# Dense feed-forward of the even layer: finer PSUM hand-over between up and down projections, and an early split of the first hidden tiles

A Trainium2 kernel in raw Bass, reviewed for correctness before it was run.

## The reference

~~~python
import jax
import jax.numpy as jnp
from jax import lax
import numpy as np
D_MODEL = 1024
BATCH = 1
SEQ = 256
DEPTH = 2
GRID_W = 64
CTX_LEN = 256
CHUNK = 128
ROWS_PER_CHUNK = CHUNK // GRID_W
A_GROUPS = 4
A_DIM = 128
A_WIDTH = A_GROUPS * A_DIM
B_HEADS = 4
B_DIM = 128
B_WIDTH = B_HEADS * B_DIM
MIX_WIDTH = A_WIDTH + B_WIDTH
REC_HEADS = 8
REC_DK = 128
REC_DV = 128
REC_WIDTH = REC_HEADS * REC_DV
SCAN_CHUNK = 64
D_FF = 2816
N_EXPERTS = 8
TOP_K = 2
D_EXPERT = 3584
EPS = 1e-6
F_FLOOR = 1e-30
kernel_name = 'hybrid_fourier_gmlp_hgrn2_moe_dit'
def rmsnorm(x, gain):
    xf = x.astype(jnp.float32)
    y = xf * lax.rsqrt(jnp.mean(xf * xf, axis=-1, keepdims=True) + EPS)
    return (y * gain.astype(jnp.float32)).astype(x.dtype)
def ada_mod(cond, w, b):
    m = jax.nn.silu(cond) @ w + b
    return jnp.split(m[..., None, :], 6, axis=-1)
def modulate(h, shift, scale):
    return h * (1.0 + scale) + shift
def even_mixer(h, w_in, gmlp_w, gmlp_b, w_out, n_chunks):
    bsz, t, _ = h.shape
    p = h @ w_in
    a = p[..., :A_WIDTH].reshape(bsz, t, A_GROUPS, A_DIM)
    uv = jax.nn.gelu(p[..., A_WIDTH:], approximate=False).reshape(bsz, t, 2, B_HEADS, B_DIM)
    u, v = uv[:, :, 0], uv[:, :, 1]
    ya = jnp.real(jnp.fft.fft2(a.astype(jnp.float32), axes=(1, 3), norm='ortho'))
    vf = v.astype(jnp.float32)
    vn = (vf - jnp.mean(vf, axis=-1, keepdims=True)) * lax.rsqrt(jnp.var(vf, axis=-1, keepdims=True) + EPS)
    vn = vn.reshape(bsz, n_chunks, CHUNK, B_HEADS, B_DIM)
    z = jnp.einsum('hts,bnshc->bnthc', gmlp_w.astype(jnp.float32), vn) + gmlp_b.astype(jnp.float32).T[:, :, None]
    yb = u.astype(jnp.float32) * z.reshape(bsz, t, B_HEADS, B_DIM)
    y = jnp.concatenate([ya.reshape(bsz, t, A_WIDTH), yb.reshape(bsz, t, B_WIDTH)], axis=-1)
    return y.astype(h.dtype) @ w_out
def split_heads(a):
    return a.reshape(a.shape[0], a.shape[1], REC_HEADS, -1)
def hgrn_gates(z, lb):
    lb = lb.reshape(REC_HEADS, REC_DK)
    f = lb + (1.0 - lb) * jax.nn.sigmoid(z)
    log_f = jnp.log(jnp.maximum(f, F_FLOOR))
    k = (1.0 - lb) * jax.nn.sigmoid(-z)
    return k, log_f
def rec_query_gate(p):
    q = jax.nn.silu(split_heads(p[..., :REC_WIDTH].astype(jnp.float32))) * REC_DK ** -0.5
    g = p[..., REC_WIDTH:2 * REC_WIDTH]
    return q, g
def rec_state_inputs(p_state, lb_fwd, lb_bwd):
    zf, zb, i = [split_heads(a.astype(jnp.float32)) for a in jnp.split(p_state, 3, axis=-1)]
    return i, hgrn_gates(zf, lb_fwd), hgrn_gates(zb, lb_bwd)
def gla_scan(q, k, v, log_f, s0):
    bsz, t, nh, _ = q.shape
    nc = t // SCAN_CHUNK
    def chunks(a):
        return a.reshape(bsz, nc, SCAN_CHUNK, nh, a.shape[-1]).transpose(1, 0, 3, 2, 4)
    lower = jnp.tril(jnp.ones((SCAN_CHUNK, SCAN_CHUNK), dtype=bool))[:, :, None]
    def step(s, blk):
        qc, kc, vc, gc = blk
        b = jnp.cumsum(gc, axis=2)
        diff = b[:, :, :, None, :] - b[:, :, None, :, :]
        decay = jnp.where(lower, jnp.exp(jnp.where(lower, diff, 0.0)), 0.0)
        scores = jnp.einsum('bhtd,bhsd,bhtsd->bhts', qc, kc, decay)
        o = scores @ vc + jnp.einsum('bhtd,bhde->bhte', qc * jnp.exp(b), s)
        b_end = b[:, :, -1:, :]
        s_new = jnp.exp(b_end[:, :, 0, :, None]) * s + jnp.einsum('bhsd,bhse->bhde', kc * jnp.exp(b_end - b), vc)
        return s_new, o
    s_fin, o = lax.scan(step, s0, (chunks(q), chunks(k), chunks(v), chunks(log_f)))
    return o.transpose(1, 0, 3, 2, 4).reshape(bsz, t, nh, -1), s_fin
def gla_final_state(k, v, log_f):
    b = jnp.cumsum(log_f, axis=1)
    return jnp.einsum('bthd,bthe->bhde', k * jnp.exp(b[:, -1:] - b), v)
def flip(a):
    return jnp.flip(a, axis=1)
def bidir_scan(q, i, fwd, bwd, s_fwd, s_bwd):
    o_f, sf_out = gla_scan(q, fwd[0], i, fwd[1], s_fwd)
    o_b, sb_out = gla_scan(flip(q), flip(bwd[0]), flip(i), flip(bwd[1]), s_bwd)
    return o_f + flip(o_b), sf_out, sb_out
def rec_output(o, g, gain, w_out, dtype):
    bsz, t = o.shape[:2]
    y = rmsnorm(o, gain.reshape(REC_HEADS, REC_DV)) * jax.nn.silu(split_heads(g.astype(jnp.float32)))
    return y.reshape(bsz, t, REC_WIDTH).astype(dtype) @ w_out
def swiglu(h, w1, w3, w2):
    return (jax.nn.silu(h @ w1) * (h @ w3)) @ w2
def moe_swiglu(h, router_w, w1, w3, w2):
    logits = (h @ router_w).astype(jnp.float32)
    top_v, top_i = lax.top_k(logits, TOP_K)
    top_p = jax.nn.softmax(top_v, axis=-1)
    comb = jnp.sum(jax.nn.one_hot(top_i, N_EXPERTS, dtype=jnp.float32) * top_p[..., None], axis=-2).astype(h.dtype)
    y = jnp.zeros_like(h)
    for e in range(N_EXPERTS):
        y = y + comb[..., e:e + 1] * swiglu(h, w1[e], w3[e], w2[e])
    return y
def setup_inputs(seed: int = 0) -> dict:
    key = jax.random.key(seed)
    ks = jax.random.split(key, 24)
    n_even = (DEPTH + 1) // 2
    n_odd = DEPTH // 2
    def nrm(k, shape, scale):
        return jax.random.normal(k, shape, jnp.float32) * scale
    def gain(k, shape, noise=0.02):
        return 1.0 + nrm(k, shape, noise)
    return {
        'x': nrm(ks[0], (BATCH, SEQ, D_MODEL), 1.0),
        'c': nrm(ks[1], (BATCH, D_MODEL), 1.0),
        'ctx': nrm(ks[2], (BATCH, CTX_LEN, D_MODEL), 1.0),
        'c_ctx': nrm(ks[3], (D_MODEL,), 1.0),
        'w_ada': nrm(ks[4], (DEPTH, D_MODEL, 6 * D_MODEL), 0.5 * D_MODEL ** -0.5),
        'b_ada': nrm(ks[5], (DEPTH, 6 * D_MODEL), 0.02),
        'norm_mix': gain(ks[6], (DEPTH, D_MODEL)),
        'norm_ffn': gain(ks[7], (DEPTH, D_MODEL)),
        'norm_out': gain(ks[8], (D_MODEL,)),
        'w_in_even': nrm(ks[9], (n_even, D_MODEL, A_WIDTH + 2 * B_WIDTH), D_MODEL ** -0.5),
        'gmlp_w': nrm(ks[10], (n_even, B_HEADS, CHUNK, CHUNK), 0.5 * CHUNK ** -0.5),
        'gmlp_b': gain(ks[11], (n_even, B_HEADS, CHUNK)),
        'w_out_even': nrm(ks[12], (n_even, MIX_WIDTH, D_MODEL), MIX_WIDTH ** -0.5),
        'w_in_odd': nrm(ks[13], (n_odd, D_MODEL, 5 * REC_WIDTH), D_MODEL ** -0.5),
        'rec_lb': gain(ks[14], (n_odd, 2, REC_WIDTH), 0.1),
        'rec_norm': gain(ks[15], (n_odd, REC_WIDTH)),
        'w_out_odd': nrm(ks[16], (n_odd, REC_WIDTH, D_MODEL), REC_WIDTH ** -0.5),
        'ffn_w1': nrm(ks[17], (n_even, D_MODEL, D_FF), D_MODEL ** -0.5),
        'ffn_w3': nrm(ks[18], (n_even, D_MODEL, D_FF), D_MODEL ** -0.5),
        'ffn_w2': nrm(ks[19], (n_even, D_FF, D_MODEL), D_FF ** -0.5),
        'router_w': nrm(ks[20], (n_odd, D_MODEL, N_EXPERTS), D_MODEL ** -0.5),
        'moe_w1': nrm(ks[21], (n_odd, N_EXPERTS, D_MODEL, D_EXPERT), D_MODEL ** -0.5),
        'moe_w3': nrm(ks[22], (n_odd, N_EXPERTS, D_MODEL, D_EXPERT), D_MODEL ** -0.5),
        'moe_w2': nrm(ks[23], (n_odd, N_EXPERTS, D_EXPERT, D_MODEL), D_EXPERT ** -0.5),
    }
def reference(x, c, ctx, c_ctx, w_ada, b_ada, norm_mix, norm_ffn, norm_out,
              w_in_even, gmlp_w, gmlp_b, w_out_even,
              w_in_odd, rec_lb, rec_norm, w_out_odd,
              ffn_w1, ffn_w3, ffn_w2, router_w, moe_w1, moe_w3, moe_w2):
    bsz, n_lat, _ = x.shape
    rows = n_lat // GRID_W
    lat_chunks = rows // ROWS_PER_CHUNK
    ctx_chunks = ctx.shape[1] // CHUNK
    lb_soft = jax.nn.softmax(rec_lb.astype(jnp.float32), axis=0)
    lower_bounds = jnp.clip(jnp.cumsum(lb_soft, axis=0) - lb_soft[:1], 0.0, 1.0)
    zero_state = jnp.zeros((bsz, REC_HEADS, REC_DK, REC_DV), jnp.float32)
    xc = ctx
    for layer in range(DEPTH):
        last = layer == DEPTH - 1
        j = layer // 2
        sh_m, sc_m, g_m, sh_f, sc_f, g_f = ada_mod(c, w_ada[layer], b_ada[layer])
        sh_mc, sc_mc, g_mc, sh_fc, sc_fc, g_fc = ada_mod(c_ctx, w_ada[layer], b_ada[layer])
        h = modulate(rmsnorm(x, norm_mix[layer]), sh_m, sc_m)
        if layer % 2 == 0:
            y = even_mixer(h, w_in_even[j], gmlp_w[j], gmlp_b[j], w_out_even[j], lat_chunks)
            if not last:
                hc = modulate(rmsnorm(xc, norm_mix[layer]), sh_mc, sc_mc)
                xc = xc + g_mc * even_mixer(hc, w_in_even[j], gmlp_w[j], gmlp_b[j], w_out_even[j], ctx_chunks)
            x = x + g_m * y
        else:
            lb_f, lb_b = lower_bounds[j, 0], lower_bounds[j, 1]
            w_in = w_in_odd[j]
            hc = modulate(rmsnorm(xc, norm_mix[layer]), sh_mc, sc_mc)
            if last:
                ic, fwc, bwc = rec_state_inputs(hc @ w_in[:, 2 * REC_WIDTH:], lb_f, lb_b)
                s_f = gla_final_state(fwc[0], ic, fwc[1])
                s_b = gla_final_state(flip(bwc[0]), flip(ic), flip(bwc[1]))
            else:
                pc = hc @ w_in
                qc, gc = rec_query_gate(pc)
                ic, fwc, bwc = rec_state_inputs(pc[..., 2 * REC_WIDTH:], lb_f, lb_b)
                oc, s_f, s_b = bidir_scan(qc, ic, fwc, bwc, zero_state, zero_state)
                xc = xc + g_mc * rec_output(oc, gc, rec_norm[j], w_out_odd[j], xc.dtype)
            p = h @ w_in
            q, g = rec_query_gate(p)
            i, fw, bw = rec_state_inputs(p[..., 2 * REC_WIDTH:], lb_f, lb_b)
            o, _, _ = bidir_scan(q, i, fw, bw, s_f, s_b)
            x = x + g_m * rec_output(o, g, rec_norm[j], w_out_odd[j], x.dtype)
        hf = modulate(rmsnorm(x, norm_ffn[layer]), sh_f, sc_f)
        if layer % 2 == 0:
            x = x + g_f * swiglu(hf, ffn_w1[j], ffn_w3[j], ffn_w2[j])
            if not last:
                hfc = modulate(rmsnorm(xc, norm_ffn[layer]), sh_fc, sc_fc)
                xc = xc + g_fc * swiglu(hfc, ffn_w1[j], ffn_w3[j], ffn_w2[j])
        else:
            x = x + g_f * moe_swiglu(hf, router_w[j], moe_w1[j], moe_w3[j], moe_w2[j])
            if not last:
                hfc = modulate(rmsnorm(xc, norm_ffn[layer]), sh_fc, sc_fc)
                xc = xc + g_fc * moe_swiglu(hfc, router_w[j], moe_w1[j], moe_w3[j], moe_w2[j])
    return rmsnorm(x, norm_out)
_drawn_inputs = setup_inputs
def setup_inputs(seed=0):
    import zlib
    import numpy as np
    out = dict(_drawn_inputs(seed))
    spreads = {}
    factors = {'ctx': 8.0,
     'c_ctx': 8.0,
     'norm_mix': 6.547,
     'norm_ffn': 10.754,
     'norm_out': 9.193,
     'gmlp_b': 6.526,
     'rec_norm': 25.106}
    for name, (base, spread) in spreads.items():
        noise = np.random.default_rng([zlib.crc32(name.encode()), seed]).standard_normal(out[name].shape)
        drawn = base * np.exp(spread * noise) if base else spread * noise
        out[name] = jnp.asarray(drawn.astype(out[name].dtype))
    for name, factor in factors.items():
        out[name] = (out[name] * factor).astype(out[name].dtype)
    return out
~~~

## The kernel before

This version passed the check below.

Parts that the change does not touch are left out, as marked.

~~~python
from contextlib import ExitStack
import numpy as np
import concourse.bass as bass
from concourse import mybir
F32 = mybir.dt.float32
F32R = mybir.dt.float32r
U8 = mybir.dt.uint8
U32 = mybir.dt.uint32
I32 = mybir.dt.int32
ALU = mybir.AluOpType
ACT = mybir.ActivationFunctionType
AX = mybir.AxisListType
P = 128
D = 1024
KT = D // P
N_LAT = 256
N_CTX = 256
NT = N_LAT + N_CTX
TT = NT // P
LT = N_LAT // P
A_G = 4
B_H = 4
HEADS = 8
HG = 2
NG = HEADS // HG
G_UNITS = 10
R_W = HEADS * P
D_FF = 2816
N_EXP = 8
D_EXP = 3584
EPS = 1e-6
F_FLOOR = 1e-30
LN_FLOOR = float(np.log(F_FLOOR))
LN_MAX = 43.0
BANK = 512
UNIT = 1024
R = 6
LEAD = 5
FF_COLS = 256
FF_IT = D_FF // FF_COLS
FF_HALF = [(0, 6), (6, FF_IT - 6)]
CB = D_EXP // BANK
EXP_KT = D_EXP // P
UP_UNITS = CB * 8
EXP_UNITS = UP_UNITS + EXP_KT
U_ADA_A = 0
U_IN_EVEN = U_ADA_A + 16
U_ADA_C = U_IN_EVEN + 12
U_OUT_EVEN = U_ADA_C + 8
U_ADA_E = U_OUT_EVEN + 8
U_FFN = U_ADA_E + 24
U_ADA_G = U_FFN + FF_IT * 6
U_IN_ODD = U_ADA_G + 48
U_OUT_ODD = U_IN_ODD + 40
U_MOE = U_OUT_ODD + 8
C_ID, C_ONE, C_IOTA, C_TRI, C_SEL = 0, 128, 256, 384, 512
C_RES = 514
DFT_CS, DFT_CT, DFT_ST = 0, 256, 768
C_DFT = 1280
LEVELS = [64, 32, 16, 8, 4, 2, 1]
C_MASK = len(LEVELS) * P
V_C, V_CC, V_NMIX, V_NFFN, V_NOUT, V_LB, V_RNORM, V_ROWS = 0, 8, 16, 32, 48, 56, 72, 80
SH_M, SC_M, G_M, SH_F, SC_F, G_F = range(6)
ARENA = 14336
X_ROWS = 0
M_A, M_U, M_V, M_ACS, M_GW, M_DFT, M_TMP = 0, 2048, 4096, 6144, 10240, 10752, 12032
MASK_F = 4096
VEC_ROWS, B_ROWS = 12544, 12672
ADA_ROW = 13312
RESID_AT = [0, 0, 16, 24, 32]
NORM_AT = [6144, 8192, 8192, 8192, 8192]
F_HID, F_SIL = 0, 6144
G_LAT = HG * N_LAT
R_KF, R_LF, R_KB, R_LB, R_V, R_T, R_Q, R_G = (G_LAT * k for k in (0, 2, 4, 6, 8, 10, 12, 13))
R_SET = 14 * G_LAT
X_ACC, X_HID, X_SIL, X_Y, X_OUT = 0, 2048, 2560, 3072, 4096
SLOTS = 128
N_OVER = 2 * N_LAT // (SLOTS + 1)
TURNS = N_EXP + N_OVER
T_TURNS, T_OVER, T_EXPERT = 0, 1, 2
O_SEL, O_ORDER, O_PICK, O_TMP = 0, 8, 16, 16 + 8 * N_OVER
# ... lines 82 to 105 left out
def build(nc, x, c, ctx_in, c_ctx, w_ada, b_ada, norm_mix, norm_ffn, norm_out, w_in_even, gmlp_wt, gmlp_b,
# ... lines 107 to 109 left out
    with es:
        def sb(name, shape, dt=F32):
            return es.enter_context(nc.sbuf_tensor(name, shape, dt))
        def sem(name):
            return es.enter_context(nc.semaphore(name))
# ... lines 115 to 155 left out
        ps = es.enter_context(nc.psum_tensor("ps", [P, 8, BANK], F32))
# ... lines 157 to 339 left out
        def _(pe):
# ... lines 341 to 358 left out
            def ada_block(n, u, bank, plus=0):
                b = n % 2
                for k in range(4):
                    hi, lo = unit(u + k, plus)
                    for kk in range(2):
# ... lines 364 to 367 left out
                        m = pe.matmul(ps[:, bank + b, :], st, lo[:, kk * BANK:(kk + 1) * BANK],
                                      start=False, stop=(kt == KT - 1))
                    m.then_inc(pe_used, 1)
            def ada_blocks(n0, count, u, bank):
                for n in range(n0, n0 + count):
                    if n - n0 >= 2:
# ... lines 374 to 378 left out
            def norm_sum(n, width):
                if 0 < n < 4:
                    pe.wait_ge(resid, RESID_AT[n] + (4 if n < 3 else KT))
                for kt in range(KT):
                    pe.wait_ge(sq_done, KT * n + kt + 1)
# ... lines 384 to 403 left out
            for blk, bank in ((0, 0), (1, 4)):
                for k in range(4):
                    hi, lo = unit(u)
                    for kk in range(2):
# ... lines 408 to 410 left out
                        for n in range(4):
                            a, b = kk * BANK + n * P, kk * BANK + (n + 1) * P
                            m = three(ps[:, bank + n, :], hi[:, a:b], lo[:, a:b], hh(kt), hl(kt), kt == 0, kt == KT - 1)
                    m.then_inc(pe_used, 1)
                    u += 1
            pe.wait_ge(a_out, 4)
            for k in range(4):
                hi, lo = unit(u)
                for kk in range(2):
                    kt = 2 * k + kk
                    for t in range(TT):
                        a, b = t * P, (t + 1) * P
                        m = three(ps[:, t, :], hh(kt, a, b), hl(kt, a, b), hi[:, kk * BANK:(kk + 1) * BANK],
                                  lo[:, kk * BANK:(kk + 1) * BANK], kt == 0, kt == KT - 1)
                m.then_inc(pe_used, 1)
                u += 1
            pe.wait_ge(u_out, 4)
# ... lines 428 to 458 left out
                                  ar(M_GW + h * P, P), start=(t == 0), stop=False, skip_group_check=True)
                    m = pe.matmul(ps[:, 4 + h, t * P:(t + 1) * P], con[32:33, C_ONE:C_ONE + P],
                                  gb_row[:, h * P:(h + 1) * P], start=False, stop=(t == TT - 1),
                                  skip_group_check=True)
                m.then_inc(y_mm, 1)
            u = U_OUT_EVEN
            for blk in range(2):
                bank = 4 * blk
                for k in range(4):
                    hi, lo = unit(u)
                    for kk in range(2):
                        kt = 2 * k + kk
                        if blk == 0:
                            pe.wait_ge(ylo_done, kt + 1 if kt >= 4 else 4)
                        else:
                            pe.wait_ge(ylo_done, 8)
                        for n in range(4):
                            a, b = kk * BANK + n * P, kk * BANK + (n + 1) * P
                            m = three(ps[:, bank + n, :], hi[:, a:b], lo[:, a:b], hh(kt), hl(kt), kt == 0, kt == KT - 1)
                    m.then_inc(pe_used, 1)
                    u += 1
            norm_sum(1, NT)
            pe.wait_ge(resid, 8)
            with pe.Fori(0, 2) as j:
                for n in range(3):
                    ada_block(n, U_ADA_E + 4 * n, 0, plus=j * 12)
                    ada_sel_mm(n, 0, j * 3 + 6 + n)
            u = U_FFN
            for half, (first, count) in enumerate(FF_HALF):
                for it in range(first, first + count):
                    bank = 4 * (it % 2)
                    if it == 0:
                        pe.wait_ge(ada_done, 12)
                    if it == first and half == 1:
                        pe.wait_ge(resid, 16)
                    elif it - first >= 2:
                        pe.wait_ge(hid_done, it - 1)
                    for w in range(2):
                        for k in range(2):
                            hi, lo = unit(u)
                            for kk in range(4):
                                kt = 4 * k + kk
                                if it == 0 and w == 0:
                                    pe.wait_ge(h_done, KT + kt + 1)
                                for n in range(2):
                                    a, b = kk * FF_COLS + n * P, kk * FF_COLS + (n + 1) * P
                                    m = three(ps[:, bank + 2 * w + n, :], hi[:, a:b], lo[:, a:b], hh(kt), hl(kt),
                                              kt == 0, kt == KT - 1)
                            m.then_inc(pe_used, 1)
                            u += 1
                pe.wait_ge(hid_done, first + count)
                for f in range(2 * count):
                    pe.wait_ge(hidlo, 2 * first + f + 1)
                    hi, lo = unit(u)
                    sl = f % 6 * NT
                    for n in range(KT):
                        m = three(ps[:, n, :], hi[:, n * P:(n + 1) * P], lo[:, n * P:(n + 1) * P],
                                  s_hi[:, sl:sl + NT], s_lo[:, sl:sl + NT], f == 0, f == 2 * count - 1)
                    m.then_inc(pe_used, 1)
                    u += 1
            norm_sum(2, NT)
            pe.wait_ge(resid, 24)
            with pe.Fori(0, 4) as j:
                for n in range(3):
                    ada_block(n, U_ADA_G + 4 * n, 0, plus=j * 12)
                    ada_sel_mm(n, 0, j * 3 + 12 + n)
            def project(g, k):
                part, half = k // 2, k % 2
                if half == 0:
                    if part == 0 and g > 0:
                        pe.wait_ge(v_rdy, g)
                    if part == 1 and g > 0:
                        pe.wait_ge(g_rdy, g)
                    if part == 2:
                        pe.wait_ge(z_out, 2 * g + 1)
                    if part == 3:
                        pe.wait_ge(z_out, 2 * g + 2)
                hi, lo = unit(U_IN_ODD + G_UNITS * g + k)
                for kk in range(4):
                    kt = 4 * half + kk
                    if g == 0 and part == 0:
                        pe.wait_ge(h_done, 2 * KT + kt + 1)
                    if part == 2:
                        for t in range(TT):
                            a, b, c = t * P, (t + 1) * P, kk * HG * P
                            m = three(ps[:, t // 2, t % 2 * 256:t % 2 * 256 + 256], hh(kt, a, b), hl(kt, a, b),
                                      hi[:, c:c + HG * P], lo[:, c:c + HG * P], kt == 0 and t % 2 == 0,
                                      kt == KT - 1 and t % 2 == 1, skip_group_check=True)
                        continue
                    for n in range(HG):
# ... lines 549 to 552 left out
                        else:
                            m = three(ps[:, part - 1, n * 256:(n + 1) * 256], hi[:, a:b], lo[:, a:b],
                                      hh(kt, 0, N_LAT), hl(kt, 0, N_LAT), kt == 0 and n == 0,
                                      kt == KT - 1 and n == HG - 1, skip_group_check=True)
                m.then_inc(pe_used, 1)
            def out_odd(k, blk):
                hi, lo = unit(U_OUT_ODD + 2 * k + blk)
# ... lines 560 to 562 left out
                for kk in range(2):
                    kt = 2 * k + kk
                    for n in range(4):
                        a, b = kk * BANK + n * P, kk * BANK + (n + 1) * P
                        dst = ps[:, 2 * blk + n // 2, n % 2 * 256:n % 2 * 256 + 256]
                        m = three(dst, hi[:, a:b], lo[:, a:b], s_hi[:, kt * N_LAT:(kt + 1) * N_LAT],
                                  s_lo[:, kt * N_LAT:(kt + 1) * N_LAT], kt == 0 and n % 2 == 0,
                                  kt == KT - 1 and n % 2 == 1, skip_group_check=True)
                m.then_inc(pe_used, 1)
            def level(g, n):
                pe.wait_ge(l_mul, len(LEVELS) * g + n + 1)
# ... lines 574 to 708 left out
            def turn_hidden(i, cb):
# ... lines 710 to 716 left out
                m.then_inc(et_mm, 1)
            def scatter(i, half):
                pe.wait_ge(ey_lo, i * 2 + (half + 1))
                if half == 0:
                    pe.wait_ge(sp_rdy, i + 1)
# ... lines 722 to 733 left out
            with pe.Fori(0, n_turns) as i:
# ... lines 735 to 737 left out
                for cb in range(CB):
# ... lines 739 to 741 left out
                    for w in range(2):
                        for k in range(4):
                            hi, lo = unit(U_MOE + v, past)
                            for kk in range(2):
                                kt = 2 * k + kk
                                g = slice(2048 + kt * P, 2048 + (kt + 1) * P)
                                m = three(ps[:, bank + w, :], s_hi[:, g], s_lo[:, g], hi[:, kk * BANK:(kk + 1) * BANK],
                                          lo[:, kk * BANK:(kk + 1) * BANK], kt == 0, kt == KT - 1)
                            m.then_inc(pe_used, 1)
                            v += 1
                            if v == 8:
# ... lines 753 to 765 left out
                for kt in range(EXP_KT):
# ... lines 767 to 769 left out
                    for n in range(2):
                        m = three(ps[:, 4 + n, :], h_hi[:, kt * P:(kt + 1) * P], h_lo[:, kt * P:(kt + 1) * P],
                                  hi[:, n * BANK:(n + 1) * BANK], lo[:, n * BANK:(n + 1) * BANK],
                                  kt == 0, kt == EXP_KT - 1)
                    m.then_inc(pe_used, 1)
                    v += 1
                    if kt == 3:
# ... lines 777 to 790 left out
        def _(pool):
# ... lines 792 to 795 left out
            def level_sub(g, n):
# ... lines 797 to 811 left out
                pool.tensor_tensor(queries[:, :, :, 0:hs], ref_b, lbk[:, :, :, 0:hs], ALU.subtract)
                pool.tensor_tensor(queries[:, :, :, hs:], lf[:, :, :, hs:], ref_f, ALU.subtract).then_inc(l_sub, 1)
            def gate_add(p, d):
                t, lfl = gate_temp(p, d), ar(base(p) + (R_LF, R_LB)[d], HG * NT)
# ... lines 816 to 827 left out
        def _(act):
            split = [0]
            def hi(u, turn=0, per=0):
                act.wait_ge(raw_in[slot(u)], turn * (per // R * 16) + 16 * fills(u))
                if per or u >= R:
                    act.wait_ge(pe_used, turn * per + (u - R + 1))
                act.activation(w_hi[:, slot(u), :], raw[:, slot(u), :], ACT.Copy).then_inc(hi_done, 1)
            def split_to(n):
                while split[0] < n:
                    hi(split[0])
                    split[0] += 1
            def ada_rows(n, bank):
                act.wait_ge(pe_used, 4 * (n + 1) if n < 4 else U_ADA_C + 4 * (n - 3))
                if n >= 2:
                    act.wait_ge(ada_sel, n - 1)
                act.activation(ar(ADA_ROW + n % 2 * BANK, BANK)[0:4, :], ps[0:4, bank + n % 2, :],
                               ACT.Copy).then_inc(ada_row, 1)
            def squares(n, width):
                for kt in range(KT):
                    if n > 0:
                        act.wait_ge(resid, RESID_AT[n] + kt + 1)
                    if n > 0 or kt >= 2:
                        act.wait_ge(sq_mm, KT * n + kt - 1)
# ... lines 851 to 856 left out
            def norm_hi(n, width):
                for kt in range(KT):
                    act.wait_ge(h32_done, KT * n + kt + 1)
                    act.activation(hh(kt, 0, width), ar(NORM_AT[n] + (3 + kt % 4) * NT, width),
                                   ACT.Copy).then_inc(hhi_done, 1)
            act.wait_ge(vec_out, 2)
            act.activation(sil[:, :], vT[:, V_C:V_C + 16], ACT.Silu).then_inc(silu_c, 1)
            act.wait_ge(silu_c, 1)
            cv = cond[:, 0:KT * 4].rearrange("p (k s) -> p s k", s=4)
            for s in range(2):
                act.activation(cv[:, s, :], sil[:, s * KT:(s + 1) * KT], ACT.Copy).then_inc(cond_hi, 1)
            act.wait_ge(lb_dif, 1)
            act.activation(lb[:, :], lb[:, :], ACT.Exp).then_inc(lb_exp, 1)
            split_to(R - 1)
            for kt in range(KT):
                act.wait_ge(x_tr, kt + 1)
                act.activation(xT[:, kt, :], ps[:, (1 + kt) % 8, :], ACT.Copy).then_inc(x_out, 1)
            act.wait_ge(x_out, 8)
            squares(0, NT)
# ... lines 876 to 880 left out
            split_to(U_IN_EVEN + 8 + LEAD)
            act.wait_ge(pe_used, U_IN_EVEN + 8)
            for n in range(4):
                act.activation(ar(M_U + n * NT, NT), ps[:, 4 + n, :], ACT.Gelu).then_inc(u_out, 1)
            split_to(U_IN_EVEN + 12 + LEAD)
            act.wait_ge(pe_used, U_IN_EVEN + 12)
            act.wait_ge(mask_rdy, 1)
            for n in range(4):
                act.activation(ar(M_V + n * BANK, BANK), ps[:, n, :], ACT.Gelu).then_inc(v_out, 1)
            for n in range(4, 6):
                split_to(U_ADA_C + 4 * (n - 3) + LEAD)
                ada_rows(n, 4)
            act.wait_ge(lnv, 1)
            act.activation(rs[:, :], rs[:, :], ACT.Sqrt).then_inc(lns, 1)
            for n in range(8):
                act.wait_ge(dft_mm, n + 1)
                g, tp = n // 2, n % 2
                acs = ar(M_ACS, TT * A_G * 256).rearrange("p (t g c) -> p t g c", t=TT, g=A_G)
                act.activation(acs[:, 2 * tp:2 * tp + 2, g, :], ps[:, n, :].rearrange("p (t c) -> p t c", t=2),
                               ACT.Copy).then_inc(dft_out, 1)
            for g in range(4):
                act.wait_ge(y_mm, g + 1)
                act.activation(hh(g), ps[:, g, :], ACT.Copy).then_inc(yhi_done, 1)
            for h in range(4):
                act.wait_ge(y32_done, h + 1)
                act.activation(hh(4 + h), ar(M_TMP + h % 2 * NT, NT), ACT.Copy).then_inc(yhi_done, 1)
            split_to(U_OUT_EVEN + 8 + LEAD)
            squares(1, NT)
            norm_std(1, NT)
            with act.Fori(0, 2) as j:
                for n in range(3):
                    for k in range(4):
                        hi(U_ADA_E + LEAD + 4 * n + k, j, 12)
                    act.wait_ge(pe_used, j * 12 + (U_ADA_E + 4 * (n + 1)))
                    act.wait_ge(ada_sel, j * 3 + (6 + n))
                    act.activation(ar(ADA_ROW + n % 2 * BANK, BANK)[0:4, :], ps[0:4, n % 2, :],
                                   ACT.Copy).then_inc(ada_row, 1)
            split[0] = U_FFN + LEAD
            norm_hi(1, NT)
            u = U_FFN
            for first, count in FF_HALF:
                for it in range(first, first + count):
                    u += 4
                    split_to(u + LEAD)
                    act.wait_ge(pe_used, u)
                    if it >= 2:
                        act.wait_ge(hid_done, it - 1)
                    act.activation(ar(F_SIL + it % 2 * 1024, 1024), ps[:, 4 * (it % 2):4 * (it % 2) + 2, :],
                                   ACT.Silu).then_inc(up_silu, 1)
                act.wait_ge(hid_done, first + count)
                for f in range(2 * count):
                    fg = 2 * first + f
                    if f >= 6:
                        act.wait_ge(pe_used, u + f - 6 + 1)
                    act.activation(s_hi[:, f % 6 * NT:(f % 6 + 1) * NT], ar(F_HID + f * NT, NT),
                                   ACT.Copy).then_inc(hidhi, 1)
                    split_to(u + f + LEAD)
                u += 2 * count
            split_to(U_ADA_G + LEAD)
            squares(2, NT)
            norm_std(2, NT)
            with act.Fori(0, 4) as j:
                for n in range(3):
                    for k in range(4):
                        hi(U_ADA_G + LEAD + 4 * n + k, j, 12)
                    act.wait_ge(pe_used, j * 12 + (U_ADA_G + 4 * (n + 1)))
                    act.wait_ge(ada_sel, j * 3 + (12 + n))
                    act.activation(ar(ADA_ROW + n % 2 * BANK, BANK)[0:4, :], ps[0:4, n % 2, :],
                                   ACT.Copy).then_inc(ada_row, 1)
            split[0] = U_IN_ODD + LEAD
            norm_hi(2, NT)
            def gate_soft(p):
                for d in range(2):
                    act.wait_ge(z_abs, 2 * p + d + 1)
                    act.activation(gate_temp(p, d), gate_temp(p, d), ACT.Exp).then_inc(z_exp, 1)
                for d in range(2):
                    act.wait_ge(z_exp, 2 * p + d + 1)
                    act.activation(gate_temp(p, d), gate_temp(p, d), ACT.Ln, bias=1.0).then_inc(soft_rdy, 1)
            def gate_k(p, d):
                act.wait_ge(soft_out, 2 * p + d + 1)
                kk = ar(base(p) + (R_KF, R_KB)[d], HG * NT)
                act.activation(kk, kk, ACT.Exp, scale=-1.0).then_inc(k_exp, 1)
            def gate_bound(p):
                for d in range(2):
                    act.wait_ge(s_cut, 2 * p + d + 1)
                    act.activation(gate_temp(p, d), gate_temp(p, d), ACT.Exp, scale=-1.0).then_inc(s_inv, 1)
                for d in range(2):
                    act.wait_ge(s_inv, 2 * p + d + 1)
                    for h in range(HG):
# ... lines 970 to 1012 left out
            for g in range(-1, NG + 1):
                p, rec, end, proj = g + 1, 0 <= g < NG, g > 0, g < NG - 1
                for k in range(G_UNITS):
# ... lines 1016 to 1019 left out
                    if k == 1 and rec:
                        act.wait_ge(pe_used, U_IN_ODD + G_UNITS * (g + 1))
                        act.activation(ar(base(g) + R_Q, G_LAT), ps[:, 2, :], ACT.Silu).then_inc(q_rdy, 1)
                        act.activation(ar(base(g) + R_G, G_LAT), ps[:, 3, :], ACT.Silu).then_inc(g_rdy, 1)
# ... lines 1024 to 1036 left out
                    if k == 4 and end:
                        for h in range(HG):
                            n = (g - 1) * HG + h
                            act.wait_ge(r32_done, n + 1)
                            act.activation(s_hi[:, n * N_LAT:(n + 1) * N_LAT],
                                           temp_lat(g - 1, 1, 0)[:, h, :], ACT.Copy).then_inc(rhi_done, 1)
                    if k == 5 and proj:
                        gate_soft(p)
                    if k == 6 and proj:
                        act.wait_ge(pe_used, U_IN_ODD + G_UNITS * p + 6)
                        act.activation(ar(base(p) + R_V, TT * HG * P), ps[:, 0:2, :], ACT.Copy).then_inc(v_rdy, 1)
                    if k == 7 and proj:
                        gate_bound(p)
# ... lines 1050 to 1057 left out
            act.wait_ge(rt_in, 16)
            act.activation(rt_hi[:, :], rt32[:, :], ACT.Copy).then_inc(rt_hid, 1)
            act.wait_ge(rt_dif, 1)
            act.activation(route[:, :, 50:51], route[:, :, 50:51], ACT.Exp).then_inc(rt_exp, 1)
            n = 0
            for part in (s_hi, s_lo):
                for t in range(LT):
                    for kq in range(2):
                        act.wait_ge(tk_mm, n + 1)
                        act.activation(part[:, t * D + kq * BANK:t * D + (kq + 1) * BANK], ps[:, 4 + n % 4, :],
                                       ACT.Copy).then_inc(tk_out, 1)
                        n += 1
            act.wait_ge(routed, 1)
            n_turns = act.value_load(trips[0:1, 0:1], min_val=N_EXP, max_val=TURNS)
            def gather_hi(k):
                act.wait_ge(ga_mm, k)
                act.activation(s_hi[:, 2048:3072], ps[:, 0:2, :], ACT.Copy).then_inc(ga_hi, 1)
            def out_hi(i):
                act.wait_ge(ey32, i + 1)
                for half in range(2):
                    act.activation(y_parts(half)[0], ar(X_Y + half * BANK, BANK), ACT.Copy).then_inc(ey_hi, 1)
            gather_hi(1)
            with act.Fori(0, n_turns) as i:
                def turned_hi(cb):
                    act.wait_ge(et_mm, i * CB + (cb + 1))
                    act.activation(h_hi[:, cb * BANK:(cb + 1) * BANK], ps[:, 6, :], ACT.Copy).then_inc(et_hi, 1)
                for v in range(EXP_UNITS):
                    hi(U_MOE + LEAD + v, i, EXP_UNITS)
                    if v == 2:
                        out_hi(i)
                    if v % 8 == 0 and 8 <= v <= UP_UNITS:
                        act.wait_ge(pe_used, i * EXP_UNITS + (U_MOE + v))
                        act.activation(ar(X_SIL, BANK), ps[:, 2 * ((v // 8 - 1) % 2), :], ACT.Silu).then_inc(eu_silu, 1)
                    if v % 8 == 4 and 12 <= v <= UP_UNITS + 4:
# ... lines 1092 to 1095 left out
            for kt in range(KT):
                act.wait_ge(resid, 32 + kt + 1)
                act.wait_ge(sq_mm, KT * 4 + kt - 1)
                act.activation(ar(NORM_AT[4] + kt % 2 * NT, N_LAT), xT[:, kt, 0:N_LAT], ACT.Square).then_inc(sq_done, 1)
# ... lines 1100 to 1106 left out
        def _(dve):
# ... lines 1108 to 1113 left out
            def lo(u, plus=0):
                dve.wait_ge(hi_done, plus + (u + 1))
                dve.tensor_tensor(w_lo[:, slot(u), :], raw[:, slot(u), :], w_hi[:, slot(u), :].bitcast(F32),
                                  ALU.subtract).then_inc(lo_done, 1)
            def split_to(n):
                while split[0] < n:
# ... lines 1120 to 1131 left out
            def norm_dve(n, width, layer, gain, sh, sc, streams):
# ... lines 1133 to 1138 left out
                def lo_h(kt):
                    dve.wait_ge(hhi_done, KT * n + kt + 1)
                    dve.tensor_tensor(hl(kt, 0, width), ar(base + (3 + kt % 4) * NT, width),
                                      hh(kt, 0, width).bitcast(F32), ALU.subtract).then_inc(h_done, 1)
                for kt in range(KT):
                    if kt >= 2:
# ... lines 1145 to 1156 left out
            def add_resid(kt, src, layer, gate, streams):
                for s in range(streams):
                    a, b = s * N_LAT, (s + 1) * N_LAT
                    m = dve.scalar_tensor_tensor(xT[:, kt, a:b], src[:, a:b],
                                                 adaT[:, layer, gate * KT + kt, s:s + 1], xT[:, kt, a:b],
                                                 ALU.mult, ALU.add)
                m.then_inc(resid, 1)
            dve.wait_ge(con_in, 16)
            dve.memset(cond[:, KT * 4:].bitcast(F32), 0.0).then_inc(vec_out, 1)
# ... lines 1166 to 1176 left out
            lbv = vT[:, V_LB:V_LB + 16]
            dve.tensor_tensor(lb[:, :], lbv, lbv, ALU.subtract).then_inc(lb_dif, 1)
            dve.wait_ge(lb_exp, 1)
            link(dve.reciprocal(lb1[:, :], lb[:, :]))
# ... lines 1181 to 1191 left out
            split_to(U_IN_EVEN + 4 + LEAD)
            dve.wait_ge(pe_used, U_IN_EVEN + 4)
            for n in range(4):
                dve.tensor_copy(ar(M_A + n * NT, NT), ps[:, n, :]).then_inc(a_out, 1)
# ... lines 1196 to 1206 left out
                split_to(U_ADA_C + 4 * (n - 3) + LEAD)
                ada_cols(n, 4, 0, slice(4 * n, 4 * n + 4), n + 1)
            dve.wait_ge(lns, 1)
            link(dve.reciprocal(rs[:, :], rs[:, :]))
            for k in range(16):
                vt = ar(M_V + k * P, P)
                dve.tensor_scalar(vt, vt, mv[:, k, 0:1], rs[:, k:k + 1], ALU.subtract, ALU.mult).then_inc(ln_done, 1)
            for g in range(4):
                dve.wait_ge(yhi_done, g + 1)
                dve.tensor_tensor(hl(g), ps[:, g, :], hh(g).bitcast(F32), ALU.subtract).then_inc(ylo_done, 1)
            for h in range(4):
                dve.wait_ge(y_mm, 4 + h + 1)
                if h >= 2:
                    dve.wait_ge(ylo_done, 4 + h - 1)
                dve.tensor_tensor(ar(M_TMP + h % 2 * NT, NT), ps[:, 4 + h, :], ar(M_U + h * NT, NT),
                                  ALU.mult).then_inc(y32_done, 1)
                dve.wait_ge(yhi_done, 4 + h + 1)
                dve.tensor_tensor(hl(4 + h), ar(M_TMP + h % 2 * NT, NT), hh(4 + h).bitcast(F32),
                                  ALU.subtract).then_inc(ylo_done, 1)
            for blk in range(2):
                split_to(U_OUT_EVEN + 4 * blk + 4 + LEAD)
                dve.wait_ge(pe_used, U_OUT_EVEN + 4 * (blk + 1))
                for n in range(4):
                    add_resid(4 * blk + n, ps[:, 4 * blk + n, :], 0, G_M, 2)
            norm_var(1, NT)
            with dve.Fori(0, 2) as j:
                for n in range(3):
                    for k in range(4):
                        lo(U_ADA_E + LEAD + 4 * n + k, plus=j * 12)
                    ada_cols(n, 0, 0, bass.ds(j * 12 + (24 + 4 * n), 4), j * 3 + (7 + n))
            split[0] = U_FFN + LEAD
            dve.wait_ge(ada_done, 12)
            norm_dve(1, NT, 0, V_NFFN, SH_F, SC_F, 2)
            u = U_FFN
            for half, (first, count) in enumerate(FF_HALF):
                for it in range(first, first + count):
                    u += 4
                    split_to(u + LEAD)
                    dve.wait_ge(up_silu, it + 1)
                    f = it - first
                    dve.tensor_tensor(ar(F_HID + f * 1024, 1024).rearrange("p (b t) -> p b t", b=2),
                                      ps[:, 4 * (it % 2) + 2:4 * (it % 2) + 4, :],
                                      ar(F_SIL + it % 2 * 1024, 1024).rearrange("p (b t) -> p b t", b=2),
                                      ALU.mult).then_inc(hid_done, 1)
                for f in range(2 * count):
                    dve.wait_ge(hidhi, 2 * first + f + 1)
                    sl = slice(f % 6 * NT, (f % 6 + 1) * NT)
                    dve.tensor_tensor(s_lo[:, sl], ar(F_HID + f * NT, NT), s_hi[:, sl].bitcast(F32),
                                      ALU.subtract).then_inc(hidlo, 1)
                    split_to(u + f + LEAD)
                u += 2 * count
                split_to(u + LEAD)
                dve.wait_ge(pe_used, u)
                for n in range(KT):
                    add_resid(n, ps[:, n, :], 0, G_F, 2)
            norm_var(2, NT)
            with dve.Fori(0, 4) as j:
                for n in range(3):
                    for k in range(4):
                        lo(U_ADA_G + LEAD + 4 * n + k, plus=j * 12)
                    ada_cols(n, 0, 1, bass.ds(j * 12 + 4 * n, 4), j * 3 + (13 + n))
            split[0] = U_IN_ODD + LEAD
            dve.wait_ge(ada_done, 24)
            norm_dve(2, NT, 1, V_NMIX, SH_M, SC_M, 2)
            def gate_out(p, d):
                dve.wait_ge(pe_used, U_IN_ODD + G_UNITS * p + 2 * d + 2)
                if d == 0 and p >= 2:
                    dve.wait_ge(o_mm, p - 1)
                if d == 1 and p > 0:
                    dve.wait_ge(gates, 2 * p)
                if d == 0 and p >= 2:
                    dve.wait_ge(rlo_done, (p - 1) * HG)
                z = ar(base(p) + (R_LF, R_LB)[d], HG * NT)
                dve.tensor_scalar(z.rearrange("p (h t) -> p h t", h=HG), ps[:, 2 * d:2 * d + 2, :], LN_FLOOR, None,
                                  ALU.max).then_inc(z_out, 1)
                dve.wait_ge(z_out, 2 * p + d + 1)
                dve.scalar_tensor_tensor(gate_temp(p, d), z, -1.0, z, ALU.mult, ALU.min).then_inc(z_abs, 1)
            def gate_logs(p, d):
                dve.wait_ge(soft_rdy, 2 * p + d + 1)
                kfl, lfl = (ar(base(p) + a[d], HG * NT) for a in ((R_KF, R_KB), (R_LF, R_LB)))
                dve.scalar_tensor_tensor(kfl, lfl, 0.0, gate_temp(p, d), ALU.max, ALU.add).then_inc(soft_out, 1)
                dve.wait_ge(soft_out, 2 * p + d + 1)
                dve.scalar_tensor_tensor(lfl, lfl, 0.0, gate_temp(p, d), ALU.min, ALU.subtract).then_inc(s_log, 1)
                dve.wait_ge(s_log, 2 * p + d + 1)
                dve.tensor_scalar(gate_temp(p, d), lfl, -LN_MAX, None, ALU.max).then_inc(s_cut, 1)
# ... lines 1292 to 1345 left out
            for g in range(-1, NG + 1):
                p, rec, end, proj = g + 1, 0 <= g < NG, g > 0, g < NG - 1
                o32, std = temp(g - 1, 1)[:, 0:G_LAT], temp(g - 1, 1)[:, G_LAT:]
                for k in range(G_UNITS):
# ... lines 1350 to 1404 left out
                    if k == 4 and end:
                        for h in range(HG):
                            n = (g - 1) * HG + h
                            dve.wait_ge(rhi_done, n + 1)
                            dve.tensor_tensor(s_lo[:, n * N_LAT:(n + 1) * N_LAT], temp_lat(g - 1, 1, 0)[:, h, :],
                                              s_hi[:, n * N_LAT:(n + 1) * N_LAT].bitcast(F32),
                                              ALU.subtract).then_inc(rlo_done, 1)
                    if k == 4 and proj:
                        for d in range(2):
# ... lines 1414 to 1427 left out
            for blk in range(2):
                dve.wait_ge(pe_used, U_OUT_ODD + 7 + blk)
                for n in range(4):
                    add_resid(4 * blk + n, ps[:, 2 * blk + n // 2, n % 2 * 256:n % 2 * 256 + 256], 1, G_M, 1)
            norm_var(3, N_LAT)
            norm_dve(3, N_LAT, 1, V_NFFN, SH_F, SC_F, 1)
            dve.wait_ge(rt_hid, 1)
            dve.tensor_tensor(rt_lo[:, :], rt32[:, :], rt_hi[:, :].bitcast(F32), ALU.subtract).then_inc(rt_rdy, 1)
            dve.wait_ge(lg_mm, 1)
            for t in range(LT):
# ... lines 1438 to 1445 left out
            link(dve.tensor_copy(route[:, :, 16:18], idx[:, :, 0:2]))
            dve.tensor_tensor(route[:, :, 50:51], route[:, :, 9:10], route[:, :, 8:9], ALU.subtract).then_inc(rt_dif, 1)
            for t in range(LT):
                for k in range(2):
# ... lines 1450 to 1497 left out
            def gather_lo(k):
                dve.wait_ge(ga_hi, k)
                dve.tensor_copy(s_lo[:, 2048:3072], ps[:, 2:4, :]).then_inc(ga_lo, 1)
            def one_hots(i):
                for t in range(LT):
# ... lines 1503 to 1510 left out
            def out_scale(i):
                dve.wait_ge(pe_used, i * EXP_UNITS + U_MOE)
                dve.wait_ge(sp_rdy, i + 1)
                dve.tensor_scalar(ar(X_Y, D).rearrange("p (b t) -> p b t", b=2), ps[:, 4:6, :], cslot[:, 0:1], None,
                                  ALU.mult).then_inc(ey32, 1)
            def out_lo(i, half):
                yh, yl = y_parts(half)
                dve.wait_ge(ey_hi, i * 2 + (half + 1))
                dve.tensor_tensor(yl, ar(X_Y + half * BANK, BANK), yh.bitcast(F32), ALU.subtract).then_inc(ey_lo, 1)
            def out_add(i, half):
# ... lines 1521 to 1568 left out
_INS = ["x", "c", "ctx", "c_ctx", "w_ada", "b_ada", "norm_mix", "norm_ffn", "norm_out", "w_in_even", "gmlp_w",
        "gmlp_b", "w_out_even", "w_in_odd", "rec_lb", "rec_norm", "w_out_odd", "ffn_w1", "ffn_w3", "ffn_w2",
        "router_w", "moe_w1", "moe_w3", "moe_w2"]
def kernel(**inputs):
# ... lines 1573 to 1576 left out
    for name in _INS:
# ... lines 1578 to 1582 left out
        args.append(nc.dram_tensor(f"in_{name}", a.shape, mybir.dt.from_np(a.dtype), kind="ExternalInput").ap())
    for name, a in zip(("cst", "msk"), constants()):
        arrays[name] = a
        args.append(nc.dram_tensor(name, a.shape, mybir.dt.from_np(a.dtype), kind="ExternalInput").ap())
    args.append(nc.dram_tensor("out", (1, N_LAT, D), F32, kind="ExternalOutput").ap())
# ... lines 1588 to 1590 left out
~~~

## The change

The change closes idle time on the tensor engine at the seams of the two-part dense FFN. The down projection starts on the four PSUM banks that the last up iteration does not use, and waits for the other four only when it reaches them. The second half's up projection starts once the first four residual additions have drained their banks. ScalarE and VectorE split the first four hidden tiles before the last up iteration, so those operands are ready when the down projection begins.

~~~diff
--- before.py
+++ after.py
@@ -488,11 +488,11 @@
                 for it in range(first, first + count):
                     bank = 4 * (it % 2)
                     if it == 0:
                         pe.wait_ge(ada_done, 12)
-                    if it == first and half == 1:
-                        pe.wait_ge(resid, 16)
-                    elif it - first >= 2:
+                    if half == 1 and it < first + 2:
+                        pe.wait_ge(resid, (12, 16)[it % 2])
+                    elif it >= 2:
                         pe.wait_ge(hid_done, it - 1)
                     for w in range(2):
                         for k in range(2):
                             hi, lo = unit(u)
@@ -505,14 +505,18 @@
                                     m = three(ps[:, bank + 2 * w + n, :], hi[:, a:b], lo[:, a:b], hh(kt), hl(kt),
                                               kt == 0, kt == KT - 1)
                             m.then_inc(pe_used, 1)
                             u += 1
-                pe.wait_ge(hid_done, first + count)
+                last = first + count - 1
+                order = [(n + 4 * ((last + 1) % 2)) % KT for n in range(KT)]
+                pe.wait_ge(hid_done, last)
                 for f in range(2 * count):
                     pe.wait_ge(hidlo, 2 * first + f + 1)
                     hi, lo = unit(u)
                     sl = f % 6 * NT
-                    for n in range(KT):
+                    for n in order:
+                        if f == 0 and n == order[4]:
+                            pe.wait_ge(hid_done, last + 1)
                         m = three(ps[:, n, :], hi[:, n * P:(n + 1) * P], lo[:, n * P:(n + 1) * P],
                                   s_hi[:, sl:sl + NT], s_lo[:, sl:sl + NT], f == 0, f == 2 * count - 1)
                     m.then_inc(pe_used, 1)
                     u += 1
@@ -916,11 +920,19 @@
                     act.activation(ar(ADA_ROW + n % 2 * BANK, BANK)[0:4, :], ps[0:4, n % 2, :],
                                    ACT.Copy).then_inc(ada_row, 1)
             split[0] = U_FFN + LEAD
             norm_hi(1, NT)
+            def hidden_hi(f, slot_free=0):
+                if slot_free:
+                    act.wait_ge(pe_used, slot_free)
+                act.activation(s_hi[:, f % 6 * NT:(f % 6 + 1) * NT], ar(F_HID + f * NT, NT), ACT.Copy).then_inc(hidhi, 1)
             u = U_FFN
             for first, count in FF_HALF:
                 for it in range(first, first + count):
+                    if it == first + count - 1:
+                        act.wait_ge(hid_done, first + 2)
+                        for f in range(4):
+                            hidden_hi(f)
                     u += 4
                     split_to(u + LEAD)
                     act.wait_ge(pe_used, u)
                     if it >= 2:
@@ -928,13 +940,10 @@
                     act.activation(ar(F_SIL + it % 2 * 1024, 1024), ps[:, 4 * (it % 2):4 * (it % 2) + 2, :],
                                    ACT.Silu).then_inc(up_silu, 1)
                 act.wait_ge(hid_done, first + count)
                 for f in range(2 * count):
-                    fg = 2 * first + f
-                    if f >= 6:
-                        act.wait_ge(pe_used, u + f - 6 + 1)
-                    act.activation(s_hi[:, f % 6 * NT:(f % 6 + 1) * NT], ar(F_HID + f * NT, NT),
-                                   ACT.Copy).then_inc(hidhi, 1)
+                    if f >= 4:
+                        hidden_hi(f, u + f - 6 + 1 if f >= 6 else 0)
                     split_to(u + f + LEAD)
                 u += 2 * count
             split_to(U_ADA_G + LEAD)
             squares(2, NT)
@@ -1236,11 +1245,19 @@
                     ada_cols(n, 0, 0, bass.ds(j * 12 + (24 + 4 * n), 4), j * 3 + (7 + n))
             split[0] = U_FFN + LEAD
             dve.wait_ge(ada_done, 12)
             norm_dve(1, NT, 0, V_NFFN, SH_F, SC_F, 2)
+            def hidden_lo(f, tile):
+                dve.wait_ge(hidhi, tile + 1)
+                sl = slice(f % 6 * NT, (f % 6 + 1) * NT)
+                dve.tensor_tensor(s_lo[:, sl], ar(F_HID + f * NT, NT), s_hi[:, sl].bitcast(F32),
+                                  ALU.subtract).then_inc(hidlo, 1)
             u = U_FFN
             for half, (first, count) in enumerate(FF_HALF):
                 for it in range(first, first + count):
+                    if it == first + count - 1:
+                        for f in range(4):
+                            hidden_lo(f, 2 * first + f)
                     u += 4
                     split_to(u + LEAD)
                     dve.wait_ge(up_silu, it + 1)
                     f = it - first
@@ -1248,12 +1265,10 @@
                                       ps[:, 4 * (it % 2) + 2:4 * (it % 2) + 4, :],
                                       ar(F_SIL + it % 2 * 1024, 1024).rearrange("p (b t) -> p b t", b=2),
                                       ALU.mult).then_inc(hid_done, 1)
                 for f in range(2 * count):
-                    dve.wait_ge(hidhi, 2 * first + f + 1)
-                    sl = slice(f % 6 * NT, (f % 6 + 1) * NT)
-                    dve.tensor_tensor(s_lo[:, sl], ar(F_HID + f * NT, NT), s_hi[:, sl].bitcast(F32),
-                                      ALU.subtract).then_inc(hidlo, 1)
+                    if f >= 4:
+                        hidden_lo(f, 2 * first + f)
                     split_to(u + f + LEAD)
                 u += 2 * count
                 split_to(u + LEAD)
                 dve.wait_ge(pe_used, u)
~~~

## The check

The check is the build for the chip, then a run in the instruction-level simulator with its race detector on. The run must end, and the outputs must be finite and agree with the reference within bounds. The ways it can end:

A. it passes
B. a data race: two accesses to the same memory (SBUF, PSUM or DRAM) that nothing orders, a PSUM bank conflict among them
C. a semaphore race: a wait that different increments can meet, or an increment or clear that is not ordered with a wait and can change what the wait sees
D. deadlock or hang: instructions wait on each other for ever, whether the build finds the cycle, the simulator stops, or the run times out
E. NaN or inf turns up in an output or on the way
F. wrong values: finite, but they differ from the reference by more than the check allows
G. a read of memory that was never written or still holds another tile's data, or an access out of bounds
H. the build refuses the kernel: no space, an operand or instruction that the hardware rules do not allow, or a check of the builder such as low-precision accumulation
I. the chip stops the program with an error

## The review, before the run

`FF_HALF` is `[(0, 6), (6, 5)]`. Half 0 runs iterations 0–5 with 12 hidden tiles, and half 1 runs iterations 6–10 with 10 tiles. Up iteration `it` fills banks `4*(it%2)` to `+3`. ScalarE reads the lower two and VectorE the upper two, so `hid_done` k+1 means that both have finished with iteration k.

**Down projection start.** This place deserves the least trust, because the bank rotation depends on parity.
- Half 0: `last` = 5, whose results are in banks 4–7. `order` begins at 4*(6%2) = 0. `pe.wait_ge(hid_done, last)` waits for 5, so iteration 4 has drained banks 0–3. `order[4]` is 4 and waits for 6 before touching banks 4–7.
- Half 1: `last` = 10, in banks 0–3. `order` begins at 4*(11%2) = 4. The wait for 10 means that iteration 9 has drained banks 4–7. `order[4]` is 0 and waits for 11.

Both are right. TensorE is in different banks from the two readers, so there is no collision. Each bank keeps its own start at `f == 0`, and the rotation does not alter the sum within a bank. `pe_used` still rides on the last matmul of a tile.

**Up projection of half 1.** `resid` stands at 8 on entering the FFN. Half 0's `add_resid(n, ps[:, n, :], ...)` raises it to 9–16 in bank order. Iteration 6 writes banks 0–3 and waits for 12. Iteration 7 writes banks 4–7 and waits for 16. Iterations 8–10 use `hid_done` 7–9, as before. In half 0, `it >= 2` equals the old condition. The early silu of iteration 6 writes `F_SIL` slot 0, whose reader, iteration 4, is covered by `hid_done` 5.

**Early `hidden_hi(0..3)`.** Tiles 0–3 come from the half's first two iterations, and `act.wait_ge(hid_done, first + 2)` waits for 2 or 8, which is exactly those.
- `s_hi` slots 0–3 in half 1 were last read by half 0 tiles 6–9. ScalarE has already waited on `pe_used` past that whole down projection in iterations 6–9.
- Slots 4 and 5 are covered in the same way.
- For `f >= 6` the slot wait `u + f - 6 + 1` is unchanged.
- The last iteration writes `F_HID` at offset 5120 or 4096, clear of tiles 0–3 at 0–2047.

**Early `hidden_lo`.** `hidhi` is still incremented in tile order, 4+8 then 4+6. `tile + 1` is therefore 1–12, then 13–22. VectorE's read of its own earlier `F_HID` writes is ordered through `hid_done`, ScalarE and `hidhi`. Reuse of `s_lo` follows from `hidhi` behind `pe_used`. In half 1 VectorE's own `pe_used` wait also covers it.

**Deadlock.**
- ScalarE's wait for `hid_done` 2 or 8 is already met by its wait one iteration earlier (3 or 8).
- VectorE's stall on `hidhi` needs only that. Weight parts for the last up iteration were split one iteration earlier, since `split_to(u + LEAD)` reaches one unit beyond them. TensorE is not held.
- In the down loop, ScalarE at f = 3 splits unit u+7, which needs `pe_used` u+2, so tiles 0 and 1 are finished. Their hidden parts are already split, and `hid_done` `last + 1` comes before VectorE's loop.
- At f = 6, unit u+10 needs tile 4, whose low part VectorE makes at f = 4.
- At the half boundary VectorE splits through unit start+4 before waiting for `pe_used`, so iteration 6 has its four units.

**Scope and numerics.** `hidden_hi` and `hidden_lo` take `f` as an argument, and VectorE reassigns `f = it - first` after its early loop. The new locals `order` and `last` could shadow an outer name only in unseen lines. Shapes, dtypes and arithmetic are unchanged, and no new buffer is allocated.

Chances: A 93, B 2, C 1, D 1, E 0.5, F 1, G 0.5, H 0.8, I 0.2.

Forecast: A

## The result

The version passed the check.

## Which parts matter

Each of these was run through the same check:

- the change without its part at lines 492 to 494 (from `if it == first and half == 1:`) of the kernel before: passed the check
- the change without its part at lines 509 to 514 (from `pe.wait_ge(hid_done, first + count)`) of the kernel before: passed the check
- the change without its part at lines 923 to 936 (from `u += 4`) of the kernel before: deadlocked ("DeadlockException: Deadlock detected! / simulate(): machine quiescent with 31 timeline(s) still parked — deadlock: /   core 0 I-10046: parked on SemWait { wait: SyncWait { sync_type: semaphore, id: 151, ant_name: Some("hidhi"), wait_mode: sem_ge_imm, wait_value: Some(1), wait_reg: None }, receive_overhead_ns: 7 }")

## Why

The change touches three engines, and what it relies on differs from seam to seam.

**ScalarE and VectorE at the last up iteration.** The runs decide this place. VectorE now calls `hidden_lo(f, 2 * first + f)` before the last iteration of a half, and its first line is `dve.wait_ge(hidhi, tile + 1)`. The version without the ScalarE part (old lines 923 to 936) deadlocked on exactly such a wait: `hidhi`, value `Some(1)`. Only the call with `first` = 0 and `f` = 0 asks for 1, at the top of trip `it` = 5.

In code order, VectorE's early calls come before its trip-5 multiply, which gives the sixth `hid_done`. Old ScalarE has `act.wait_ge(hid_done, first + count)`, here 6, before its first `hidhi` increment. VectorE therefore waits for ScalarE's first split, while ScalarE waits for the multiply behind VectorE's wait. The message prints only the VectorE side; ScalarE's place follows from the code.

The full version breaks the cycle. ScalarE calls `hidden_hi` at the top of the same trip, after `act.wait_ge(hid_done, first + 2)`. That asks for 2 or 8, and trips 4 and 9 have already asked for 3 and 8. The four tiles come from the half's first two multiplies, so the low wait is also enough for the data.

**Weight units during the early split.** In trip 4 VectorE has run `split_to(u + LEAD)` with `u` = `U_FFN + 20`, which covers units up to `U_FFN + 24`. Trip 5 uses units 20 to 23, so TensorE can go on while VectorE waits. Trip 9 prepares trip 10 in the same way.

**First write of the down projection.** `pe.wait_ge(hid_done, last)` frees only the banks of the last iteration but one. `order` starts at bank 0 in half 0 (`last` = 5) and at bank 4 in half 1 (`last` = 10). The wait for `last + 1` stands before `order[4]`. VectorE's multiply follows `dve.wait_ge(up_silu, it + 1)`, so `hid_done` also covers ScalarE's read of the lower two banks. A fixed order from bank 0 would still be right in half 0. In half 1 it would put the first matmul into bank 0, which iteration 10's silu may still be reading (not run).

**First writes of half 1.** `resid` is 8 on entry, and VectorE adds banks 0 to 7 in order. Trip 6 writes banks 0 to 3 after 12; trip 7 writes banks 4 to 7 after 16. Had trip 7 also used 12, its first unit would be the exposed one. VectorE has already split that unit before the residual additions, and it writes banks 4 and 5 (not run).

**Reuse of `s_hi` and `s_lo`.** In half 1 the early splits overwrite slots 0 to 3, last read by half 0's tiles 6 to 9. ScalarE has passed `act.wait_ge(pe_used, u)` in trips 6 to 9, which lies beyond that down projection. VectorE waited on `pe_used` before its additions.

**What the other runs say.** Without the `resid` part, and without the `hid_done` part, the kernel still passed. The older waits there are coarser and ask for more, so neither TensorE change is needed for correctness. These runs do not show that the new values are the smallest safe ones. No run leaves out only the VectorE part, and none measures time saved.

## On a chip

The pass does not show that the overlap saves time on a chip; nothing shown measures it. The new hand-over keeps TensorE in other banks than the two readers, and the Trainium skill's page "PSUM — Partial Sum Buffer" reports that accesses to different banks ran clean on trn2, but this kernel was not run there.

## The review in hindsight

The forecast was right. The deciding step for the hardest place was "ScalarE's wait for `hid_done` 2 or 8 is already met by its wait one iteration earlier (3 or 8)", followed by the count that the last iteration's weight units were already split. The run without the ScalarE part shows that a hang can arise at this place.

The review named the bank rotation as least trustworthy, and its numbers there hold. However, the runs show that the TensorE parts can each be dropped safely, while VectorE's early wait needs ScalarE's early split. The review stated that dependence ("VectorE's stall on `hidhi` needs only that") but did not say that the VectorE part would hang without the ScalarE part.

It also stated that `hid_done` means both readers have finished without quoting `dve.wait_ge(up_silu, it + 1)`, the line that makes it true.

## What to carry to other kernels

When a consumer's wait is moved earlier in its program, check that the producer's increment stands ahead of every wait that depends on the consumer's later work; here the consumer's move without the producer's deadlocked. Write the two engines' programs side by side at that trip and put numbers on each wait. Where a finer wait replaces a coarser one, list everything the coarser one also covered: here trip 7 had no wait of its own before, and needs one once trip 6 waits only for 12.
